# A change to a kernel

A Trainium2 kernel in raw Bass. Each change is traced through the code before it is run; then its result is given, and at the end why.

## The inputs

From the reference program:

~~~python
D_MODEL = 1024
BATCH = 1
SEQ = 512
DEPTH = 2
GRID_W = 64
CTX_LEN = 256
N_MIXERS = 4
N_PER_TYPE = tuple(len(range(m, DEPTH, N_MIXERS)) for m in range(N_MIXERS))
NORM_EPS = 1e-6
CHUNK = 64
HG_DK = 128
HG_HEADS = D_MODEL // HG_DK
HG_DV = D_MODEL // HG_HEADS
HG_WIDTH = HG_HEADS * HG_DK
AT_HD = 64
AT_HEADS = D_MODEL // AT_HD
AT_KV_HEADS = AT_HEADS // 4
AT_GROUP = AT_HEADS // AT_KV_HEADS
AT_Q_DIM = AT_HEADS * AT_HD
AT_KV_DIM = AT_KV_HEADS * AT_HD
AT_QKV_DIM = AT_Q_DIM + 2 * AT_KV_DIM
AT_WINDOW = 128
AT_BLOCK = 128
ROPE_BASE = 10000.0
AXIS_DIM = AT_HD // 2
RT_DK = 256
RT_HEADS = D_MODEL // RT_DK
RT_DV = 2 * RT_DK
RT_QK_DIM = RT_HEADS * RT_DK
RT_V_DIM = RT_HEADS * RT_DV
RT_IN_DIM = 2 * RT_QK_DIM + 2 * RT_V_DIM
RW_HEAD = 64
RW_HEADS = D_MODEL // RW_HEAD
RW_DECAY_LORA = max(32, int(round(1.8 * D_MODEL ** 0.5 / 32)) * 32)
RW_AAA_LORA = max(32, int(round(1.8 * D_MODEL ** 0.5 / 32)) * 32)
RW_GN_EPS = 64e-5
D_FF = 2816
F32 = jnp.float32
~~~

The reference program's inputs, by name, type and shape:

~~~text
x: float32 [1, 512, 1024]
c: float32 [1, 1024]
ctx: float32 [1, 256, 1024]
c_ctx: float32 [1024]
ada_w: float32 [2, 1024, 6144]
ada_b: float32 [2, 6144]
norm1_g: float32 [2, 1024]
norm2_g: float32 [2, 1024]
ffn_w_up: float32 [2, 1024, 5632]
ffn_conv_w: float32 [2, 3, 3, 2816]
ffn_conv_b: float32 [2, 2816]
ffn_w_down: float32 [2, 2816, 1024]
hg_w_in: float32 [1, 1024, 5120]
hg_lb_logits: float32 [3, 1024]
hg_norm_g: float32 [1, 128]
hg_w_out: float32 [1, 1024, 1024]
at_w_qkv: float32 [1, 1024, 1536]
at_b_qkv: float32 [1, 1536]
at_sink: float32 [1, 16]
at_w_out: float32 [1, 1024, 1024]
rt_w_in: float32 [0, 1024, 6144]
rt_decay_exp: float32 [0, 2, 4]
rt_w_out: float32 [0, 2048, 1024]
rw_mix: float32 [0, 6, 1024]
rw_w_rkv: float32 [0, 3, 1024, 1024]
rw_w0: float32 [0, 2, 1024]
rw_w1: float32 [0, 2, 1024, 64]
rw_w2: float32 [0, 2, 64, 1024]
rw_a0: float32 [0, 2, 1024]
rw_a1: float32 [0, 2, 1024, 64]
rw_a2: float32 [0, 2, 64, 1024]
rw_g1: float32 [0, 1024, 160]
rw_g2: float32 [0, 160, 1024]
rw_k_k: float32 [0, 1024]
rw_k_a: float32 [0, 1024]
rw_r_k: float32 [0, 16, 64]
rw_ln_w: float32 [0, 1024]
rw_ln_b: float32 [0, 1024]
rw_w_out: float32 [0, 1024, 1024]
final_norm_g: float32 [1024]
~~~

## The kernel

This version passes the check below. Parts that the changes do not touch are left out, as marked.

~~~python
from contextlib import ExitStack
import concourse.bass as bass
from concourse import mybir
F32 = mybir.dt.float32
F32R = mybir.dt.float32r
BF16 = mybir.dt.bfloat16
U8 = mybir.dt.uint8
ALU = mybir.AluOpType
ACT = mybir.ActivationFunctionType
AX = mybir.AxisListType
P = 128
D = 1024
KC = D // P
CTX, LAT = 256, 512
TOK = CTX + LAT
NCH = TOK // P
CCH = CTX // P
FF = 2816
FC = FF // P
GROUPS = (8, 8, 6)
HEADS = 8
GRID_H, GRID_W = LAT // 64, 64
EPS = 1e-6
LEVELS = 7
AT_SCALE = 64 ** -0.5
FWD = list(range(NCH))
BWD = list(range(CCH - 1, -1, -1)) + list(range(NCH - 1, CCH - 1, -1))
assert sum(GROUPS) == FC
PC0, PL0, PE0 = 512 - CTX, 512, 512 + LAT
HG0, HG1 = 128, 128 + TOK
HG_HALVES = [(slice(HG0, 512), slice(0, 384)), (slice(512, HG1), slice(384, TOK))]
T_HG, T_HGO = 0, 5 * HEADS
T_FF0 = T_HGO + KC
FF_TILES = 2 * FC + len(GROUPS) * KC
T_AT = T_FF0 + FF_TILES
T_ATO = T_AT + 12
T_FF1 = T_ATO + KC
TILES = T_FF1 + FF_TILES
ADA_GROUPS = 24
ADA_FIRST = 4
NB = 3
AHEAD = 2
SH1, SC1, G1, SH2, SC2, G2 = range(6)
SMALL = {}
# ... lines 45 to 49 left out
NSMALL = _at
class Tally:
    def __init__(self, base=0):
        self.n = base
    def add(self, n=1):
        self.n += n
        return self
    def now(self, back=0):
        return self.n - back
    def some(self, back=0):
        return self.n - back > 0
    def times(self, m, plus):
        return m * self.n + plus
    def half(self, back=0, unit=1):
        return unit * ((self.n - back + 1) // 2)
def trunk(nc, small_in, x_in, ada_in, w_in, ident_in, masks_in, rope_in, rot_in, tri_in, out):
    ctx = ExitStack()
    with ctx:
        def sb(name, shape, dt=F32, scope=ctx):
            return scope.enter_context(nc.sbuf_tensor(name, shape, dt))
        def sem(name):
            return ctx.enter_context(nc.semaphore(name))
        X = sb("X", [P, KC, TOK])
        with ExitStack() as s:
            PT = [[sb(f"PT{i}{b}", [P, 4, 4, P], F32, s) for b in range(2)] for i in range(2)]
            PT5 = [sb(f"PT5{i}", [P, 4, 2, P], F32, s) for i in range(2)]
            PB = [sb(f"PB{i}", [P, 5 * P + 1], F32, s) for i in range(3)]
        HH = sb("HH", [P, KC, TOK], F32R)
        HL = sb("HL", [P, KC, TOK], F32R)
        Y = sb("Y", [P, KC, TOK])
        with ExitStack() as s:
            WR = [sb(f"WR{i}", [P, KC, P], F32, s) for i in range(NB)]
        WL = [sb(f"WL{i}", [P, KC, P], F32R) for i in range(NB)]
        WH = [sb(f"WH{i}", [P, KC, P], F32R) for i in range(NB)]
# ... lines 84 to 86 left out
        AR = [sb(f"ada_raw{i}", [P, 2, 512]) for i in range(4)]
# ... lines 88 to 90 left out
        sqrt_set = sb("sqrt_set", [P, 1])
        masks = sb("masks", [P, LEVELS + 1, P], U8)
        small = sb("small", [P, NSMALL])
        sig_c = sb("sig_c", [P, KC, 2])
# ... lines 95 to 104 left out
        def part(name):
            a, b = SMALL[name]
            return small[:, a:b]
# ... lines 108 to 117 left out
        with ExitStack() as s:
            FD = [sb(f"FD{i}", [P, 2, TOK], F32, s) for i in range(2)]
            KK = [sb(f"KK{i}", [P, 2, TOK], F32, s) for i in range(2)]
            QQ = [sb(f"QQ{i}", [P, 2, TOK], F32, s) for i in range(2)]
            Q = sb("Q", [P, TOK], F32, s)
            VT = sb("VT", [P, TOK], F32, s)
            V = sb("V", [P, TOK], F32, s)
            RF = sb("RF", [P, TOK], F32, s)
            RB = sb("RB", [P, TOK], F32, s)
            PS = sb("PS", [P, TOK], F32, s)
            SF = sb("SF", [P, NCH - 1, P], F32, s)
            SB = sb("SB", [P, NCH - 1, P], F32, s)
            KL = [sb(f"KL{i}", [P, TOK], F32, s) for i in range(2)]
        with ExitStack() as s:
            GH = sb("GH", [P, max(GROUPS), TOK], F32R, s)
            GL = sb("GL", [P, max(GROUPS), TOK], F32R, s)
            UW = (GRID_H + 2) * (GRID_W + 2)
            UP = [sb(f"UP{i}", [P, UW + CTX + 2], F32, s) for i in range(2)]
            ACC = [sb(f"ACC{i}", [P, TOK], F32, s) for i in range(2)]
            row2 = sb("row2", [P, 512], F32, s)
        with ExitStack() as s:
            KH = [sb(f"KH{i}", [P, TOK], F32R, s) for i in range(2)]
            KO = [sb(f"KO{i}", [P, TOK], F32R, s) for i in range(2)]
            QH = [sb(f"QH{i}", [P, 4, LAT], F32R, s) for i in range(2)]
            QO = [sb(f"QO{i}", [P, 4, LAT], F32R, s) for i in range(2)]
            AVT = sb("AVT", [P, TOK], F32, s)
            AV = [sb(f"AV{i}", [P, NCH, P], F32, s) for i in range(2)]
            KX = sb("KX", [P, CTX], F32, s)
            RAW = [sb(f"RAW{i}", [P, LAT], F32, s) for i in range(2)]
            ROT = sb("ROT", [P, LAT], F32, s)
# ... lines 148 to 155 left out
        SLOT = [ctx.enter_context(nc.psum_tensor(f"slot{i}", [P, 1024], F32)) for i in range(2)]
        MA = ctx.enter_context(nc.psum_tensor("MA", [P, 1024], F32))
        MB = ctx.enter_context(nc.psum_tensor("MB", [P, 1024], F32))
        LAT_SLOTS = [t[:, a:a + LAT] for t in (SLOT[0], SLOT[1], MA) for a in (0, 512)]
        NS = len(LAT_SLOTS)
        mask_stage = Y[:, 6:8, :].rearrange("p c t -> p (c t)")[:, 0:(LEVELS + 1) * P]
        SQ = [Y[:, 0, :], Y[:, 1, :]]
        SSQ = Y[:, 2, :]
        NT = [Y[:, 3, :], Y[:, 4, :]]
# ... lines 165 to 199 left out
        BACK, FORE = 0, 1
        def ada_row(n):
            return row0 if n < ADA_FIRST else RB if n < ADA_FIRST + HEADS else row2
        def of_level(t, at, tokens, s):
            whole = t[:, :, :]
            return bass.AP(whole.tensor, whole.offset + at, [list(whole.ap[0]), [2 * s, tokens // (2 * s)], [TOK + s, 2], [1, s]])
        def half(t, plane, s, which):
            return t[:, plane, :].rearrange("p (n two s) -> p n two s", two=2, s=s)[:, :, which, :]
        def total(t, plane, s, which):
            return half(t, plane, s, which)[:, :, 0:1]
        def spread_totals(t, plane, s, which):
            return total(t, plane, s, which).to_broadcast([P, TOK // (2 * s), s])
        def padded(u):
            return u[:, 0:UW].rearrange("p (h w) -> p h w", w=GRID_W + 2), u[:, UW:]
        def window(bi):
            first = max(bi - 1, 0)
            return first, min(bi + 1, LAT // P - 1) - first + 1
        UNITS = [(i, bi, r, half) for i in range(2) for bi in range(LAT // P) for r in range(4) for half in range(2)]
        PAIRS = len(UNITS) // 2
        BLOCKS = PAIRS // 4
        LEAD = 2
        NPB = len(PB)
        def chunks(u):
            return 2 + window(UNITS[u][1])[1]
        def fifths(u):
            return sum(1 for j in range(0, u, 4) if chunks(j) == 5)
        def spans(layer_tokens):
            lat = (slice(PL0, PE0), slice(CTX, TOK), 0)
            return [(slice(PC0, PL0), slice(0, CTX), 1), lat] if layer_tokens == TOK else [lat]
        def pieces_after():
            after, n, t = {}, 4 * ADA_FIRST, 5
# ... lines 231 to 245 left out
        PIECES = pieces_after()
# ... lines 247 to 258 left out
            def load_piece(n):
                i = n - 4 * ADA_FIRST
                if i >= 4:
                    sp.wait_ge(pair_used, i // 2 - 1)
                sp.dma_start(AR[i % 4][:, :, :], ada_in[n].rearrange("p (f o) -> p f o", f=2)).then_inc(piece_in[i % 4], 16)
# ... lines 264 to 282 left out
            def split_heads():
                pool.wait_ge(tile_done, T_HGO)
                for h in range(HEADS - 1):
                    pool.wait_ge(y_ready, h + 1)
                    pool.tensor_scalar(HH[:, h, :], Y[:, h, :], 1.0, 0.0, ALU.mult, ALU.add).then_inc(early_hi, 1)
                    pool.wait_ge(early_hi, h + 1)
                    pool.tensor_tensor(HL[:, h, :], Y[:, h, :], HH[:, h, :].bitcast(F32), ALU.subtract).then_inc(early_lo, 1)
            split_heads()
            def sink_columns():
                pool.wait_ge(nsink_ready, 1)
                for u in range(len(UNITS)):
                    i, bi, r, part = UNITS[u]
                    hd, n = i * 8 + part * 4 + r, chunks(u)
                    if u >= NPB:
                        pool.wait_ge(p_turned, u - NPB + 1)
                    pool.tensor_scalar(PB[u % NPB][:, n * P:n * P + 1], nsink[:, hd:hd + 1], 1.0, 0.0, ALU.mult, ALU.add).then_inc(sink_col, 1)
                    if u >= 3:
                        scaled_probs(u - 3)
                for u in range(len(UNITS) - 3, len(UNITS)):
                    scaled_probs(u)
            def scaled_probs(u):
                n = chunks(u) * P
                pool.wait_ge(rden_ready, u + 1)
                pool.tensor_scalar(PB[u % NPB][:, 0:n], PB[u % NPB][:, 0:n], rden[u % 4][:, :], 1.0, ALU.mult, ALU.mult).then_inc(probs_scaled, 1)
# ... lines 307 to 309 left out
        def _(pe):
            mm = nc.tensor.matmul
            turn = nc.tensor.transpose
            tile, rows, pieces, stats, sums, parts = Tally(), Tally(), Tally(), Tally(), Tally(), Tally()
            def chunk(c):
                return slice(PC0 + c * P, PC0 + (c + 1) * P)
            def begin_tile(s):
                assert tile.now() % 2 == s
                tile.add()
                pe.wait_ge(w_split, tile.now())
                if tile.some(2):
                    pe.wait_ge(evacuated[s], tile.half(2))
            def products(s, half, k, hi, lo, kn=KC, hg=False):
                po, to = HG_HALVES[half] if hg else spans(TOK)[half][:2]
                w = tile.now(1) if (tile.now(1)) % 2 == s else tile.now(2)
                mm(SLOT[s][:, po], WH[w % NB][:, k, :], hi[:, k, to], start=(k == 0), stop=False)
                mm(SLOT[s][:, po], WH[w % NB][:, k, :], lo[:, k, to], start=False, stop=False)
                last = mm(SLOT[s][:, po], WL[w % NB][:, k, :], hi[:, k, to], start=False, stop=(k == kn - 1))
                if half == 1 and k == kn - 1:
                    last.then_inc(tile_done, 1)
            def both_halves(s, k, hi, lo, kn=KC):
                w = tile.now(1) if (tile.now(1)) % 2 == s else tile.now(2)
                for part, (wt, x) in enumerate(((WH, hi), (WH, lo), (WL, hi))):
                    for po, to, _ in spans(TOK):
                        last = mm(SLOT[s][:, po], wt[w % NB][:, k, :], x[:, k, to], start=(k == 0 and part == 0), stop=(k == kn - 1 and part == 2))
                if k == kn - 1:
                    last.then_inc(tile_done, 1)
            def half_tile(s, half, hi, lo, kn=KC, hg=False):
                for k in range(kn):
                    products(s, half, k, hi, lo, kn, hg)
            def first_tiles(tokens, tokens1=None, hg=False):
                for s in range(2):
                    begin_tile(s)
                done = parts.now()
                parts.add(KC)
                for k in range(KC):
                    pe.wait_ge(lo_ready, done + k + 1)
                    for s in range(2):
                        for half in range(2) if (tokens, tokens1 or tokens)[s] == TOK else (1,):
                            products(s, half, k, HH, HL, hg=hg)
            def full_tile(s, tokens, hi, lo, kn=KC, hg=False):
                begin_tile(s)
                if tokens == TOK and not hg:
                    for k in range(kn):
                        both_halves(s, k, hi, lo, kn)
                    return
                if tokens == TOK:
                    half_tile(s, 0, hi, lo, kn, hg)
                half_tile(s, 1, hi, lo, kn, hg)
            def third_tile(tokens, hg=False):
                begin_tile(0)
                for k in range(KC):
                    if tokens == TOK and not hg:
                        both_halves(0, k, HH, HL)
                    else:
                        for half in range(2) if tokens == TOK else (1,):
                            products(0, half, k, HH, HL, hg=hg)
            def more_tiles(pairs, tokens, hi, lo, kn=KC):
                for _ in range(pairs):
                    full_tile(0, tokens, hi, lo, kn)
                    full_tile(1, tokens, hi, lo, kn)
            def ada_turn():
                pe.wait_ge(ada_copied, rows.now())
                if rows.some(1):
                    pe.wait_ge(ada_ready, rows.now(1))
                for m in range(4):
                    last = mm(MB[:, 512 + 2 * m:514 + 2 * m], ada_row(rows.now(1))[:, m * P:(m + 1) * P], fold[:, :], start=True, stop=True)
                last.then_inc(ada_turned, 1)
            def ada_products(src, k):
                for f in range(4):
                    c = 2 * k + f
                    last = mm(MB[32 * f:32 * f + 32, 0:512], silu_w[:, c, :], src(f), start=(k == 0), stop=(k == 2))
                return last
            def ada_pair(k):
                i = pieces.now()
                pieces.add(2)
                for j in range(i, i + 2):
                    pe.wait_ge(piece_in[j % 4], 16 * (j // 4 + 1))
                ada_products(lambda f: AR[(i + f // 2) % 4][:, f % 2, :], k).then_inc(pair_used, 1)
                if k == 2:
                    rows.add()
            def ada_tiles(trips, tokens, hi, lo, kn=KC):
                for _ in range(trips):
                    for j in range(4):
                        begin_tile(j % 2)
                        for k in range(kn):
                            both_halves(j % 2, k, hi, lo, kn)
                            if j % 2 and k == 3:
                                ada_pair(j - 1)
                    ada_turn()
            def token_sums(src, first, dst=MA):
                stats.add()
                for c in range(first, NCH):
                    last = mm(dst[:, c:c + 1], src[:, c * P:(c + 1) * P], ones[:, :], start=True, stop=True)
                last.then_inc(ss_ready, 1)
            def spread(first):
                pe.wait_ge(rstd_ready, stats.now())
                for c in range(first, NCH):
                    last = mm(MB[:, chunk(c)], rstd6[:, c:c + 1].to_broadcast([P, P]), ident[:, :], start=True, stop=True)
                last.then_inc(rstd_spread, 1)
            def keep_busy(n):
                for _ in range(n):
                    mm(MA[:, 512:768], ident[:, :], small[:, 0:256], start=True, stop=True)
            def norm_pe(first, more=True):
                sums.add(KC - 1)
                if more:
                    keep_busy(6)
                pe.wait_ge(sq_added, sums.now())
                pe.wait_ge(ada_ready, rows.now())
                token_sums(SSQ, first)
                if more:
                    keep_busy(1)
                spread(first)
                if more:
                    keep_busy(7)
            pe.wait_ge(silu_ready, 1)
            for g in range(ADA_FIRST):
                pe.wait_ge(ada0_in[g], 16 if g else 64)
                for k in (0, 2):
                    if g == 0:
                        last = ada_products(lambda f: AR[k + f // 2][:, f % 2, :], k)
                    else:
                        last = ada_products(lambda f: AD0[:, 4 * g - 4 + k + f // 2, f % 2, :], k)
                last.then_inc(ada0_used, 1)
                rows.add()
                if g == 0:
                    pe.wait_ge(fold_ready, 1)
                ada_turn()
                if g == ADA_FIRST - 2:
                    sums.add(KC - 1)
                    pe.wait_ge(sq_added, sums.now())
                    token_sums(SSQ, 0)
            pe.wait_ge(ada_ready, rows.now())
            spread(0)
            level, head, scored, mixed = Tally(), Tally(), Tally(), Tally()
            def level_scores(b, n):
                if n != 0:
                    level.add()
                    pe.wait_ge(level_ready, level.now())
                if n >= 0:
                    mixed.add()
                    pe.wait_ge(keys_mixed, mixed.now())
                if scored.some(0):
                    pe.wait_ge(scores_read, scored.now())
                scored.add()
                for c in range(NCH):
                    t = slice(c * P, (c + 1) * P)
                    if n < 0:
                        last = mm(MA[:, chunk(c)], KL[1][:, t], Q[:, t], start=True, stop=True)
                    else:
                        last = mm(MA[:, chunk(c)], KL[n % 2][:, t], of_level(QQ[b], c * P, P, 2 ** n), start=True, stop=True)
                last.then_inc(scores_done, 1)
            def value_turn(b):
                for c in range(NCH):
                    last = turn(MB[:, chunk(c)], VT[:, c * P:(c + 1) * P], ident[:, :])
                last.then_inc(v_turned, 1)
            def key_value(b):
                pe.wait_ge(kq_final, head.now())
                pe.wait_ge(ada_ready, rows.now())
                pe.wait_ge(v_ready, head.now())
                for plane, dst in ((0, MB), (1, MA)):
                    if dst is MA:
                        pe.wait_ge(scores_read, scored.now())
                    for c in range(NCH):
                        last = turn(dst[:, chunk(c)], KK[b][:, plane, c * P:(c + 1) * P], ident[:, :])
                    last.then_inc(k_turned, 1)
                for n, (kt, dst, order) in enumerate(((RF, MB, FWD), (RB, MA, BWD))):
                    pe.wait_ge(kt_ready, head.times(2, n - 1))
                    for c in order[:-1]:
                        t = slice(c * P, (c + 1) * P)
                        last = mm(dst[:, chunk(c)], kt[:, t], V[:, t], start=True, stop=True)
                    last.then_inc(kv_done, 1)
            def outputs(b):
                pe.wait_ge(states_ready, head.times(2, 0))
                for c in range(NCH):
                    t = slice(c * P, (c + 1) * P)
                    f, k = FWD.index(c), BWD.index(c)
                    last = mm(MB[:, chunk(c)], V[:, t], PS[:, t], start=True, stop=(f == 0 and k == 0))
                    if f > 0:
                        last = mm(MB[:, chunk(c)], SF[:, f - 1, :], QQ[b][:, FORE, t], start=False, stop=(k == 0))
                    if k > 0:
                        last = mm(MB[:, chunk(c)], SB[:, k - 1, :], QQ[b][:, BACK, t], start=False, stop=True)
                last.then_inc(o_done, 1)
            def head_sums():
                pe.wait_ge(o_squared, head.now())
                pe.wait_ge(o_evac, head.now())
                token_sums(RF, 0, MB)
            def head_spread():
                spread(0)
            def head_step(b, parity, tail=True, project=True):
                def between(n):
                    if tail and n == 0:
                        key_value(1 - b)
                    if tail and n == 1:
                        outputs(1 - b)
                    if n == 2:
# ... lines 506 to 525 left out
                for n in range(10):
                    if project:
                        s = (parity + n // 2) % 2
                        if n % 2 == 0:
                            begin_tile(s)
                        half_tile(s, n % 2, HH, HL, hg=True)
                    elif 2 <= n < HEADS + 1:
                        pe.wait_ge(early_lo, n - 1)
                        head_products(n - 2)
                    between(n)
            def head_products(k):
                for s in range(2):
                    for half in range(2):
                        products(s, half, k, HH, HL)
            first_tiles(TOK, hg=True)
            third_tile(TOK, hg=True)
            for j in range(3, 5):
                full_tile(j % 2, TOK, HH, HL, hg=True)
            head_step(0, 1, tail=False)
            for _ in range(3):
# ... lines 546 to 561 left out
            def feed_forward():
                gated.add(2)
                for g, n in enumerate(GROUPS):
# ... lines 565 to 577 left out
                    if g < 2:
                        ada_tiles(1, TOK, GH, GL, n)
                        more_tiles(1, TOK, GH, GL, n)
                    else:
                        more_tiles(KC // 2 - 1, TOK, GH, GL, n)
            norm_pe(0)
# ... lines 584 to 586 left out
            def value_turns(dst):
                for c in range(NCH):
                    last = turn(dst[:, chunk(c)], AVT[:, c * P:(c + 1) * P], ident[:, :])
                last.then_inc(v_turned, 1)
            def at_projections():
                first_tiles(TOK, LAT)
                third_tile(LAT)
                full_tile(1, LAT, HH, HL)
                full_tile(0, LAT, HH, HL)
                full_tile(1, TOK, HH, HL)
                full_tile(0, TOK, HH, HL)
                pe.wait_ge(evacuated[1], tile.half(1))
                value_turns(MB)
                for j in range(4):
                    full_tile((j + 1) % 2, LAT, HH, HL)
                full_tile(1, TOK, HH, HL)
            def at_scores_of(k):
# ... lines 604 to 607 left out
                first, n = window(bi)
                q = slice(bi * P, (bi + 1) * P)
                lat = slice(CTX + first * P, CTX + (first + n) * P)
                for po, to in ((slice(PC0, PL0), slice(0, CTX)), (slice(PL0, PL0 + n * P), lat)):
                    for e, (a, b) in enumerate(((QH, KH), (QH, KO), (QO, KH))):
                        for part, S in enumerate((MB, MA)):
                            hp = slice(64 * part, 64 * part + 64)
                            last = mm(S[:, po], a[i][hp, r, q], b[i][hp, to], start=(e == 0), stop=(e == 2))
                last.then_inc(at_scores, 2)
            def at_turn(u):
# ... lines 618 to 623 left out
                if chunks(u) == 5:
                    if u % 4 == 0 and fifths(u):
                        pe.wait_ge(last_ready, fifths(u))
                    at = (2 * (r % 2) + part) * P
                    last = turn(SLOT[1][:, at:at + P], PB[u % NPB][:, 4 * P:5 * P], ident[:, :])
                last.then_inc(p_turned, 1)
            def at_values(v, cs):
                i, bi, _, _ = UNITS[8 * v]
                first, n = window(bi)
                at = [0, 1] + [CCH + first + j for j in range(n)]
                if cs[0] == 0:
                    pe.wait_ge(pt_ready, 8 * v + 8)
# ... lines 636 to 639 left out
                for c in cs:
                    for part in range(2):
                        hp = slice(64 * part, 64 * part + 64)
                        probs = PT[v % 2][part][:, c, :, :] if c < 4 else PT5[v % 2][:, :, part, :]
                        last = mm(SLOT[1][hp, 512:1024], AV[i][:, at[c], hp], probs, start=(c == 0), stop=(c == n + 1))
                if cs[-1] == n + 1:
                    last.then_inc(pv_done, 1)
# ... lines 647 to 671 left out
            def lat_begin():
                tile.add()
                pe.wait_ge(w_split, tile.now())
                f = lat.now()
                lat.add()
                if f >= NS:
                    pe.wait_ge(slot_free[f % NS], f // NS)
                return f, tile.now(1)
            def lat_products(opened, k, kn, hi, lo):
                f, w = opened
                dst, t = LAT_SLOTS[f % NS], slice(CTX, TOK)
                mm(dst, WH[w % NB][:, k, :], hi[:, k, t], start=(k == 0), stop=False)
                mm(dst, WH[w % NB][:, k, :], lo[:, k, t], start=False, stop=False)
                last = mm(dst, WL[w % NB][:, k, :], hi[:, k, t], start=False, stop=(k == kn - 1))
                if k == kn - 1:
                    last.then_inc(tile_done, 1)
# ... lines 688 to 720 left out
        def _(act):
# ... lines 722 to 725 left out
            def split_high(last):
                while high.now() <= min(last, TILES - 1):
                    t = high.now()
                    act.wait_ge(w_in_done[t % NB], 16 * (t // NB + 1))
                    go(WH[t % NB][:, :, :], WR[t % NB][:, :, :], ACT.Copy).then_inc(w_hi_done, 1)
                    high.add()
            def next_tile():
                split_high(tile.now() + AHEAD)
                tile.add()
                act.wait_ge(tile_done, tile.now())
# ... lines 736 to 739 left out
            def skip_tiles(n):
                split_high(tile.now() + n - 1 + AHEAD)
                tile.add(n)
            def token_std(scale, first, src=MA):
                stats.add()
                act.wait_ge(ss_ready, stats.now())
                go(std6[:, first:NCH], src[:, first:NCH], ACT.Sqrt, bias=eps_t[:, :], scale=scale).then_inc(std_ready, 1)
            def square(c, t):
                if c >= 2:
                    act.wait_ge(sq_added, added.now() + max(1, c - 2))
                go(SQ[c % 2][:, t], X[:, c, t], ACT.Square).then_inc(sq_ready, 1)
            def norm_act(tokens, shift, tiles=None, early=False, ring=None):
                t = slice(TOK - tokens, TOK)
                for c in range(KC if tiles is not None else 0):
                    if c == 1:
                        go(sqrt_set[:, :], eps_t[:, :], ACT.Sqrt)
                    if tiles is not None:
                        split_high(tiles + c + AHEAD)
                        if ring is None:
                            act.wait_ge(evacuated[c % 2], tiles // 2 + c // 2 + 1)
                        else:
                            act.wait_ge(slot_free[(ring + c) % NS], (ring + c) // NS + 1)
                    square(c, t)
# ... lines 763 to 769 left out
                for c in range(KC):
# ... lines 771 to 773 left out
                    act.wait_ge(normed, norms.now())
                    for _, to, v in spans(tokens):
                        last = go(HH[:, c, to], NT[c % 2][:, to], ACT.Identity, bias=ada[:, shift + c, v:v + 1])
                    last.then_inc(hi_ready, 1)
            def ada_copy():
                rows.add()
                act.wait_ge(pair_used, rows.times(2, -2 * ADA_FIRST))
                go(ada_row(rows.now(1))[:, 0:512], MB[:, 0:512], ACT.Copy).then_inc(ada_copied, 1)
            rows = Tally(ADA_FIRST)
            def mixer_hi(tokens, first=0):
                t = slice(TOK - tokens, TOK)
                for c in range(first, KC):
                    go(HH[:, c, t], Y[:, c, t], ACT.Copy).then_inc(hi_ready, 1)
            head = Tally()
            def decays(b, plane, s):
                next_tile()
                go(FD[b][:, plane, :], SLOT[s][:, HG0:HG1], ACT.Sigmoid)
                go(KK[b][:, 1 - plane, :], SLOT[s][:, HG0:HG1], ACT.Sigmoid, scale=-1.0).then_inc(evacuated[s], 1)
            def query(s, h):
                next_tile()
                go(Q[:, :], SLOT[s][:, HG0:HG1], ACT.Copy, scale=oml[:, h:h + 1]).then_inc(evacuated[s], 1)
            mixes, scores = Tally(), Tally()
            def mix_keys(b, n):
                s = 2 ** n
                mixes.add()
                if n:
                    act.wait_ge(keys_ready, mixes.now(1))
                if n or scores.some():
                    act.wait_ge(scores_done, scores.times(LEVELS + 1, n))
                for plane in range(2):
                    k = KL[n % 2][:, :].rearrange("p (n two s) -> p n two s", two=2, s=s)[:, :, plane, :]
                    last = go(k, half(KK[b], plane, s, plane), ACT.Copy)
                last.then_inc(keys_mixed, 1)
            def values(s):
                next_tile()
                go(VT[:, :], SLOT[s][:, HG0:HG1], ACT.Copy).then_inc(evacuated[s], 1)
            def gate(s, h):
                next_tile()
                go(Y[:, h, :], SLOT[s][:, HG0:HG1], ACT.Sigmoid).then_inc(gate_sig, 1)
            def value_copy(b):
                act.wait_ge(v_turned, head.now())
                go(V[:, :], MB[:, PC0:PE0], ACT.Copy).then_inc(v_ready, 1)
            def key_copies():
                for n, (dst, src) in enumerate(((RF, MB), (RB, MA))):
                    act.wait_ge(k_turned, head.times(2, n - 1))
                    go(dst[:, :], src[:, PC0:PE0], ACT.Copy).then_inc(kt_ready, 1)
            def output_copies():
                act.wait_ge(o_done, head.now())
                go(RF[:, :], MB[:, PC0:PE0], ACT.Square).then_inc(o_squared, 1)
                go(V[:, :], MB[:, PC0:PE0], ACT.Copy, scale=hgn).then_inc(o_evac, 1)
            def head_step(b, parity, h, tail=True, project=True):
                s = parity
                mix_keys(b, 0)
# ... lines 827 to 856 left out
            for c in range(KC):
                square(c, slice(0, TOK))
            added.add(KC - 1)
            for g in range(ADA_FIRST):
# ... lines 861 to 864 left out
            split_high(1)
            norm_act(TOK, SH1 * KC, early=True)
            decays(0, FORE, 0)
            decays(0, BACK, 1)
# ... lines 869 to 882 left out
            def feed_forward(tokens):
                freed.add(2)
                def body(i, adds):
                    for b in range(2):
# ... lines 887 to 893 left out
                        if tokens == TOK:
                            go(cx[:, 1:1 + CTX], SLOT[0][:, PC0:PL0], ACT.Copy)
                        t0 = TOK - tokens
                        go(ACC[b][:, t0:TOK], SLOT[0][:, PE0 - tokens:PE0], ACT.Identity, scale=cw[b][:, 4:5], bias=cw[b][:, 9:10]).then_inc(evacuated[0], 1)
# ... lines 898 to 914 left out
            def lat_feed_forward():
# ... lines 916 to 932 left out
                def gate_chunk(i, b, back):
                    f = lat.now(1 + 2 * back)
                    act.wait_ge(conv_done, conv_n.now(back))
                    go(ACC[b][:, CTX:TOK], ACC[b][:, CTX:TOK], ACT.Gelu).then_inc(gelu_done, 1)
                    act.wait_ge(slot_free[f % NS], f // NS + 1)
                    go(GH[:, i, CTX:TOK], ACC[b][:, CTX:TOK], ACT.Copy).then_inc(g_hi, 1)
                for g, n in enumerate(GROUPS):
# ... lines 940 to 946 left out
                    if g < len(GROUPS) - 1:
                        skip_tiles(KC)
                    else:
                        tile.add(KC)
            conv_n, freed = Tally(), Tally()
# ... lines 952 to 955 left out
            def raw(s, j):
                if j % 6 > 0:
                    next_tile()
                n = j - j // 6
                if n >= 2:
                    act.wait_ge(roped, n - 1)
                go(RAW[n % 2][:, :], SLOT[s][:, PL0:PE0], ACT.Identity, bias=bqkv[:, j:j + 1]).then_inc(evacuated[s], 1)
            def rounded(i, j):
                act.wait_ge(rope_sum, 5 * i + j + 1)
                dst = KH[i][:, CTX:TOK] if j == 0 else QH[i][:, j - 1, :]
                go(dst, RAW[(5 * i + j) % 2][:, :], ACT.Copy).then_inc(rope_hi, 1)
            def value_copy_at(i, src):
                vals.add()
                act.wait_ge(v_turned, vals.now())
                go(AV[i][:, :, :], src[:, PC0:PE0].rearrange("p (c f) -> p c f", f=P), ACT.Copy).then_inc(v_ready, 1)
            def projected(i):
                next_tile()
                if i == 1:
                    act.wait_ge(roped, 1)
                go(KX[:, :], SLOT[0][:, PC0:PL0], ACT.Identity, bias=bqkv[:, i * 6:i * 6 + 1])
                raw(0, i * 6)
                if i == 1:
# ... lines 978 to 981 left out
                next_tile()
                go(AVT[:, :], SLOT[1][:, PC0:PE0], ACT.Identity, bias=bqkv[:, i * 6 + 5:i * 6 + 6]).then_inc(evacuated[1], 1)
                rounded(i, 4)
            def at_exp(u):
                n = chunks(u) * P + 1
                act.wait_ge(row_max, u + 1)
                act.wait_ge(sink_col, u + 1)
                go(PB[u % NPB][:, 0:n], PB[u % NPB][:, 0:n], ACT.Exp, scale=-1.0, bias=nmax[u % 4][:, :], accum_out=den[u % 4][:, :]).then_inc(probs_ready, 1)
            def at_copy(u):
                _, _, r, part = UNITS[u]
                v = u // 8
                act.wait_ge(p_turned, u + 1)
                if v >= 2 and u % 8 == 0:
                    act.wait_ge(pv_done, v - 1)
                go(PT[v % 2][part][:, :, r, :], SLOT[0][:, 512 * part:512 * part + 512].rearrange("p (c q) -> p c q", q=P), ACT.Copy).then_inc(pt_ready, 1)
                if chunks(u) == 5 and u % 4 == 3:
                    go(PT5[v % 2][:, r - 1:r + 1, :, :], SLOT[1][:, 0:512].rearrange("p (r h q) -> p r h q", r=2, h=2), ACT.Copy).then_inc(last_ready, 1)
            def attention():
                at_exp(0)
                at_exp(1)
                value_copy_at(1, SLOT[0])
                for u in range(2, 2 * LEAD):
                    at_exp(u)
                for k in range(PAIRS):
                    at_copy(2 * k)
                    at_copy(2 * k + 1)
                    for u in range(2 * k + 2 * LEAD, min(2 * k + 2 * LEAD + 2, len(UNITS))):
                        at_exp(u)
# ... lines 1010 to 1019 left out
        def _(dve):
# ... lines 1021 to 1024 left out
            def split_low(last):
                while low.now() <= min(last, TILES - 1):
                    t = low.now()
                    dve.wait_ge(w_hi_done, t + 1)
                    tt(WL[t % NB][:, :, :], WR[t % NB][:, :, :], WH[t % NB][:, :, :].bitcast(F32), ALU.subtract).then_inc(w_split, 1)
                    low.add()
            def mark(ins):
                steps.add()
                ins.then_inc(dve_step, 1)
            def settle():
                dve.wait_ge(dve_step, steps.now())
            def link(ins):
                mark(ins)
                settle()
# ... lines 1039 to 1057 left out
            def ada_add(j):
                dve.wait_ge(ada_turned, rows.now())
                tt(ada[:, j:j + 4, :], MB[:, 512:520].rearrange("p (m v) -> p m v", v=2),
                   ada_b[:, j:j + 4].unsqueeze(2).to_broadcast([P, 4, 2]), ALU.add).then_inc(ada_ready, 1)
            def add_square(c, tokens):
                t = slice(TOK - tokens, TOK)
                if c == 0:
                    return
                dve.wait_ge(sq_ready, squares.now() + c + 1)
                if c > 1:
                    dve.wait_ge(sq_added, added.now())
                added.add()
                tt(SSQ[:, t], SQ[0][:, t] if c == 1 else SSQ[:, t], SQ[c % 2][:, t], ALU.add).then_inc(sq_added, 1)
            def token_rstd(first):
                stats.add()
                dve.wait_ge(std_ready, stats.now())
                nc.vector.reciprocal(rstd6[:, first:NCH], std6[:, first:NCH]).then_inc(rstd_ready, 1)
# ... lines 1075 to 1085 left out
            def norm_dve(tokens, gain, scale, shift, early=False):
                t = slice(TOK - tokens, TOK)
                squares.add(KC)
                if scale is not None:
# ... lines 1090 to 1099 left out
                def scaled(c):
                    if c >= 2:
                        dve.wait_ge(lo_ready, lows + c - 1)
                    for po, to, v in spans(tokens):
                        last = stt(NT[c % 2][:, to], X[:, c, to], coef[:, c, v:v + 1], MB[:, po], ALU.mult, ALU.mult)
                    last.then_inc(normed, 1)
                def low(c):
                    his.add()
                    dve.wait_ge(hi_ready, his.now())
                    for _, to, v in spans(tokens):
                        last = stt(HL[:, c, to], NT[c % 2][:, to], ada[:, shift + c, v:v + 1], HH[:, c, to].bitcast(F32), ALU.add, ALU.subtract)
                    last.then_inc(lo_ready, 1)
                scaled(0)
# ... lines 1113 to 1120 left out
            def mixer_lo(tokens, first=0):
                t = slice(TOK - tokens, TOK)
                for c in range(first, KC):
                    his.add()
                    dve.wait_ge(hi_ready, his.now())
                    tt(HL[:, c, t], Y[:, c, t], HH[:, c, t].bitcast(F32), ALU.subtract).then_inc(lo_ready, 1)
            def residual(tokens, gate):
                for c in range(KC):
                    split_low(tile.now() + AHEAD)
                    tile.add()
                    dve.wait_ge(tile_done, tile.now())
                    for po, to, v in spans(tokens):
                        last = stt(X[:, c, to], SLOT[c % 2][:, po], ada[:, gate + c, v:v + 1], X[:, c, to], ALU.mult, ALU.add)
                    last.then_inc(evacuated[c % 2], 1)
            def last_residual(tokens, gate):
                for c in range(KC):
                    split_low(tile.now() + AHEAD)
                    tile.add()
                    dve.wait_ge(tile_done, tile.now())
                    for po, to, v in spans(tokens):
                        last = stt(X[:, c, to], SLOT[c % 2][:, po], ada[:, gate + c, v:v + 1], X[:, c, to], ALU.mult, ALU.add)
                    last.then_inc(evacuated[c % 2], 1)
                    if c > 0:
                        add_square(c - 1, tokens)
                add_square(KC - 1, tokens)
            head, level = Tally(), Tally()
            def forget(b, parity, h):
                tile.add(2)
                dve.wait_ge(evacuated[parity], tile.half())
                tile.add()
                dve.wait_ge(evacuated[1 - parity], tile.half())
                tile.add(2)
                f = FD[b][:, :, :].rearrange("p d t -> p (d t)")
                link(ts(f, f, oml[:, h:h + 1], lbv[:, h:h + 1], ALU.mult, ALU.add))
            def decayed_queries(b):
                mark(tt(QQ[b][:, :, :], Q[:, :].unsqueeze(1).to_broadcast([P, 2, TOK]), FD[b][:, :, :], ALU.mult))
            def diagonal(b):
                level.add()
                tt(KL[1][:, :], KK[b][:, 0, :], KK[b][:, 1, :], ALU.add).then_inc(level_ready, 1)
            def merge_keys(b, n):
                s = 2 ** n
                settle()
                mixed.add()
                dve.wait_ge(keys_mixed, mixed.now())
                k, f = KK[b], FD[b]
                tt(half(k, 0, s, 0), half(k, 0, s, 0), spread_totals(f, FORE, s, 1), ALU.mult)
                last = tt(half(k, 1, s, 1), half(k, 1, s, 1), spread_totals(f, BACK, s, 0), ALU.mult)
                last.then_inc(keys_ready, 1)
            mixed = Tally()
            def merge_queries(b, n, done):
                s = 2 ** n
                dve.wait_ge(scores_done, done)
                q, f = QQ[b], FD[b]
                tt(half(q, FORE, s, 1), half(q, FORE, s, 1), spread_totals(f, FORE, s, 0), ALU.mult)
                last = tt(half(q, BACK, s, 0), half(q, BACK, s, 0), spread_totals(f, BACK, s, 1), ALU.mult)
                if n < LEVELS - 1:
                    level.add()
                    last.then_inc(level_ready, 1)
                else:
                    last.then_inc(kq_final, 1)
            def merge_totals(b, n):
                if n < LEVELS - 1:
                    dve.wait_ge(level_ready, level.now())
                else:
                    dve.wait_ge(kq_final, head.now())
                s = 2 ** n
                for plane in (FORE, BACK):
                    mark(tt(total(FD[b], plane, s, 0), total(FD[b], plane, s, 0), total(FD[b], plane, s, 1), ALU.mult))
            taken = Tally()
            def take(n):
                taken.add()
                dve.wait_ge(scores_done, taken.now())
                if taken.some(1):
                    dve.wait_ge(scores_read, taken.now(1))
                for c in range(2):
                    t = slice(c * TOK // 2, (c + 1) * TOK // 2)
                    last = nc.vector.copy_predicated(
                        PS[:, t].rearrange("p (c t) -> p c t", t=P), masks[:, n:n + 1, :].to_broadcast([P, NCH // 2, P]),
                        MA[:, PC0 + t.start:PC0 + t.stop].rearrange("p (c t) -> p c t", t=P))
                last.then_inc(scores_read, 1)
            def states(b):
                settle()
                for n, (st, plane, src, order) in enumerate(((SF, FORE, MB, FWD), (SB, BACK, MA, BWD))):
                    dve.wait_ge(kv_done, head.times(2, n - 1))
                    for j, c in enumerate(order[:-1]):
                        kv = src[:, PC0 + c * P:PC0 + (c + 1) * P]
                        if j == 0:
                            ins = cp(st[:, 0, :], kv)
                        else:
                            ins = stt(st[:, j, :], st[:, j - 1, :], FD[b][:, plane, c * P:c * P + 1], kv, ALU.mult, ALU.add)
                        if j < NCH - 2:
                            link(ins)
                    ins.then_inc(states_ready, 1)
            def head_out(h):
                dve.wait_ge(rstd_spread, stats.now())
                link(tt(V[:, :], V[:, :], MB[:, PC0:PE0], ALU.mult))
                y = Y[:, h:h + 1, :].rearrange("p o t -> p (o t)")
                tt(y, y, V[:, :], ALU.mult).then_inc(y_ready, 1)
            def gate(s, h):
                dve.wait_ge(gate_sig, gates.add().now())
                y = Y[:, h:h + 1, :].rearrange("p o t -> p (o t)")
                tt(y, y, SLOT[s][:, HG0:HG1], ALU.mult).then_inc(evacuated[s], 1)
            gates = Tally()
            def head_step(b, parity, h, j0, tail=True, project=True):
                forget(b, parity, h)
                first = tile.now()
# ... lines 1227 to 1234 left out
                head.add()
                take(LEVELS)
                for n in range(LEVELS):
                    merge_keys(b, n)
                    if tail and n == 0:
# ... lines 1240 to 1243 left out
                    if project and n in (0, 2, 3, 4):
                        split_low(first + (3 if n == 0 else n + 2))
                rows.add()
                ada_add(j0)
                if project:
                    gate(parity, h + 1)
            norm_dve(TOK, norm_g[0][:, 0, :], SC1 * KC, SH1 * KC, early=True)
            dve.wait_ge(masks_in_done, 16)
            mark(cp(masks[:, :, :].rearrange("p n t -> p (n t)"), mask_stage))
# ... lines 1253 to 1268 left out
            def feed_forward(tokens):
# ... lines 1270 to 1274 left out
                def body(i, adds, col=None):
                    for b in range(2):
# ... lines 1277 to 1285 left out
                        for j, k in enumerate(taps):
# ... lines 1287 to 1293 left out
                            if j < len(taps) - 1:
                                link(ins)
                            else:
                                ins.then_inc(conv_done, 1)
                        tile.add()
# ... lines 1299 to 1325 left out
                def gate_mult(b, back):
                    f = lat.now(1 + 2 * back)
                    dve.wait_ge(gelu_done, conv_n.now(back))
                    dve.wait_ge(tile_done, tile.now(2 * back))
                    tt(ACC[b][:, CTX:TOK], ACC[b][:, CTX:TOK], LAT_SLOTS[f % NS], ALU.mult).then_inc(slot_free[f % NS], 1)
                def gate_low(i, b, back):
                    dve.wait_ge(g_hi, conv_n.now(back))
                    tt(GL[:, i, CTX:TOK], ACC[b][:, CTX:TOK], GH[:, i, CTX:TOK].bitcast(F32), ALU.subtract).then_inc(g_lo, 1)
# ... lines 1334 to 1393 left out
            SWAP = [(p + 16) % 32 for p in range(32)]
            def rope_sums(n):
                b = n % 2
                i, j = n // 5, n % 5
                dve.wait_ge(evacuated[j % 2], (T_AT + 6 * i + j) // 2 + 1)
                link(nc.vector.stream_shuffle(ROT[:, :], RAW[b][:, :], SWAP))
                mark(tt(RAW[b][:, :], RAW[b][:, :], rope[:, 0, :], ALU.mult))
                mark(tt(ROT[:, :], ROT[:, :], rope[:, 1, :], ALU.mult))
                settle()
                tt(RAW[b][:, :], RAW[b][:, :], ROT[:, :], ALU.add).then_inc(rope_sum, 1)
            def rope_low(n):
                i, j = n // 5, n % 5
                hi, lo = (KH[i][:, CTX:TOK], KO[i][:, CTX:TOK]) if j == 0 else (QH[i][:, j - 1, :], QO[i][:, j - 1, :])
                dve.wait_ge(rope_hi, n + 1)
                tt(lo, RAW[n % 2][:, :], hi.bitcast(F32), ALU.subtract).then_inc(roped, 1)
# ... lines 1409 to 1421 left out
            def edges(bi):
                at = 5 if bi == 0 else 0
                return edge[:, at * P:(at + 2 + window(bi)[1]) * P]
            def masked_max(u):
                i, bi, r, part = UNITS[u]
                hd, n = i * 8 + part * 4 + r, chunks(u)
                dve.wait_ge(at_scores, u + 1 + (u + 1) % 2)
                if u >= NPB:
                    dve.wait_ge(p_turned, u - NPB + 1)
                if u >= 4:
                    dve.wait_ge(probs_ready, u - 3)
                nc.vector.tensor_tensor_reduce(PB[u % NPB][:, 0:n * P], (MB, MA)[part][:, PC0:PC0 + n * P], edges(bi), -AT_SCALE,
                                               nsink[:, hd:hd + 1], ALU.add, ALU.min, nmax[u % 4][:, :]).then_inc(row_max, 1)
            def inverse_sum(u):
                dve.wait_ge(probs_ready, u + 1)
                if u >= 4:
                    dve.wait_ge(probs_scaled, u - 3)
                nc.vector.reciprocal(rden[u % 4][:, :], den[u % 4][:, :]).then_inc(rden_ready, 1)
            def at_evac(v):
                i, bi, _, _ = UNITS[8 * v]
                dve.wait_ge(pv_done, v + 1)
                cp(Y[:, i * 4:i * 4 + 4, CTX + bi * P:CTX + (bi + 1) * P], SLOT[1][:, 512:1024].rearrange("p (r q) -> p r q", q=P)).then_inc(at_out, 1)
# ... lines 1444 to 1464 left out
def kernel(**inputs):
# ... lines 1466 to 1471 left out
    def cols(v):
        return np.ascontiguousarray(v.reshape(-1, P).T)
    def tiles(w):
        k, n = w.shape
        if k < D:
            w = np.concatenate([w, np.zeros((D - k, n), w.dtype)])
        return w.reshape(KC, P, n // P, P).transpose(2, 1, 0, 3)
# ... lines 1479 to 1489 left out
    def feed(layer):
        up, down = a["ffn_w_up"][layer], a["ffn_w_down"][layer]
        u, v = tiles(up[:, :FF]), tiles(up[:, FF:])
        out, at = [], 0
        for n in GROUPS:
            for c in range(at, at + n):
                out += [u[c:c + 1], v[c:c + 1]]
            out.append(tiles(down[at * P:(at + n) * P]))
            at += n
        return out
# ... lines 1500 to 1527 left out
    rope = np.stack([np.tile(np.cos(ang).T, (2, 1)), np.tile(np.sin(ang).T, (2, 1))], axis=1).astype(f)
# ... lines 1529 to 1542 left out
    aps = [nc.dram_tensor(f"in_{n}", v.shape, mybir.dt.from_np(v.dtype), kind="ExternalInput").ap() for n, v in arrays.items()]
    out = nc.dram_tensor("out", (P, KC, LAT), F32, kind="ExternalOutput").ap()
# ... lines 1545 to 1549 left out
~~~

## The check

Each version is built for the chip and then run in the instruction-level simulator with its race detector on. The run must end, and the outputs must be finite and agree with the reference within bounds. A version can fail by a data race, a semaphore race, a deadlock, NaN or inf, wrong values, a read of memory that it has not written, or a refusal by the build. The simulator fills memory that was never written with NaN and refuses most reads of bytes that still belong to an earlier tile.

## Change 1, to the kernel above

~~~diff
--- before.py
+++ after.py
@@ -452,12 +452,19 @@
                 if scored.some(0):
                     pe.wait_ge(scores_read, scored.now())
                 scored.add()
+                keys = KL[1] if n < 0 else KL[n % 2]
+                w = 64 if n == 6 else 32
                 for c in range(NCH):
-                    t = slice(c * P, (c + 1) * P)
-                    if n < 0:
-                        last = mm(MA[:, chunk(c)], KL[1][:, t], Q[:, t], start=True, stop=True)
-                    else:
-                        last = mm(MA[:, chunk(c)], KL[n % 2][:, t], of_level(QQ[b], c * P, P, 2 ** n), start=True, stop=True)
+                    for j in range(P // w):
+                        i = j ^ 1 if n >= 5 else j
+                        at = c * P + i * w
+                        if n < 0:
+                            queries = Q[:, at:at + w]
+                        elif n < 5:
+                            queries = of_level(QQ[b], at, w, 2 ** n)
+                        else:
+                            queries = QQ[b][:, i % 2, at:at + w]
+                        last = mm(MA[j * w:(j + 1) * w, PC0 + at:PC0 + at + w], keys[:, c * P + j * w:c * P + (j + 1) * w], queries, start=True, stop=True)
                 last.then_inc(scores_done, 1)
             def value_turn(b):
                 for c in range(NCH):
~~~

### Trace

1. The diff has one hunk, in `level_scores` on PE.
- It adds `keys` (KL[1] or KL[n % 2]) and `w` (64 for n == 6, otherwise 32).
- One 128x128 matmul per chunk becomes 128/w matmuls, each w key columns by w query columns.
- Each writes MA partitions j*w..(j+1)*w and columns PC0 + at .. + w. Queries come from Q, `of_level`, or a plain slice of QQ plane i % 2.
- Semaphores are untouched: `scores_done` is still incremented once, after the loops.

2. Indices for n = -1. Here w = 32, j = 0..3 and i = j, so at = c*128 + 32j.
- First trip (c=0, j=0): keys KL[1][:, 0:32], queries Q[:, 0:32], output MA[0:32, 256:288].
- Middle (c=2, j=1): at = 288, output MA[32:64, 544:576].
- Last (c=5, j=3): at = 736, keys 736:768, output MA[96:128, 992:1024].

`chunk(c)` starts at PC0 + c*P, so key row and query column land where the old product put them. The diagonal lies in these blocks.

3. Indices for n = 0..4. Could `of_level(QQ[b], at, w, 2 ** n)` leave its row or take the wrong plane? It gives dims [2s, 32/(2s)], [768+s, 2], [1, s].
- n=0: 16 x 2 x 1 = 32 elements, alternating plane 0 at offset 0 and plane 1 at offset 769.
- n=4: 1 x 2 x 16 = 32 elements: plane 0 at at..at+15, plane 1 at at+16..at+31.
- The last at = 736 with s=16 ends at 736 + 784 + 15 = 1535, the last element of a 2*768 row.

at is a multiple of 32, hence of 2s, so phase and plane agree with the old 128-token pattern. A pair that first splits at level n ≤ 4 shares a 2s group of at most 32 tokens, so it lies in a diagonal block.

4. Indices for n = 5 and 6. Is the crossing right?
- n=5: w = 32, (j,i) = (0,1), (1,0), (2,3), (3,2). The old pattern had s = 32: tokens 0..31 of a 64 group from plane 0, 32..63 from plane 1. Block i = 1 is the second half and i % 2 = 1; i = 2 begins a group and takes plane 0. For c=0, j=0, keys 0:32 meet QQ plane 1 tokens 32:64, in MA[0:32, 288:320].
- n=6: w = 64, (0,1) and (1,0). The last trip (c=5, j=1, i=0) has at = 640, keys 704:768, plane 0 tokens 640:704, output MA[64:128, 896:960].

Both crossing quadrants are written, for both directions. With diagonal and levels together, every (key, query) pair of a chunk is computed at its own level: the formulas cover what a highest-differing-bit mask selects. The mask contents come from an input built in left-out lines.

5. Operand legality.
- K is 128 partitions, so one row tile. Output starts are 0, 32, 64, 96 with M = 32, or 0, 64 with M = 64. The Trainium skill's TensorE page ties the column tile to the output's start partition at 32 multiples.
- `ada_products` uses `MB[32 * f:32 * f + 32, 0:512]` with F32 moving data up to f = 3; `at_values` uses 64-partition outputs with F32 AV. Both forms are built already.
- Columns: PC0 = 256 and blocks of 32 or 64 on multiples of their width never straddle column 512, so no output crosses a bank.
- KL, Q and QQ are F32 throughout, so no dtype changes.

6. Accumulation bits. Each matmul has start=True, stop=True. Could a later block's start erase an earlier one in the same bank and quadrant? The PSUM page says first_mm clears the bits, not the data. No block is accumulated onto afterwards, so the earlier data stays.

7. Ordering. PE waits `scores_read` before the first write, and `last.then_inc(scores_done, 1)` sits on the last of 24 matmuls (12 at n=6). The skill states matmuls complete in program order, so the count implies all blocks landed and all KL, Q and QQ reads ended. DVE `take` waits `scores_done` at its tally, then increments `scores_read` on its second copy. ACT `mix_keys` waits `scores_done` before rewriting KL; DVE `merge_queries` waits it before changing QQ. The totals stay one per call. As for a bank conflict among column tiles, the skill says different column tiles may access one bank at the same time, and only row tiles may not; the row tile is single here.

8. Coverage against the reader. `take(n)` reads all of MA[:, 256:1024] on all 128 partitions, through `copy_predicated`, while only blocks are now written. What lies in the rest?
- From the second score onward, diagonal blocks are fresh and the other bytes hold either older scores or what was there at the start. Masked-out positions are not copied into PS, so older values do no harm.
- Level 5 takes fresh off-diagonal 32-blocks, level 6 fresh 64-quadrants.
- The first take follows n = -1 of the first head. The printed PE code before it writes MA only through `token_sums(SSQ, 0)`, columns 0:6; `keep_busy` belongs to the later `norm_pe`, and `head_step(0, 1, tail=False)` skips `key_value`, which would fill MA. So on the printed lines, off-block bytes such as MA[32:64, 256:288] may still be the NaN fill when first read.

Do they reach a result? The level mask selects only the diagonal there. The NaN is the source of a predicated copy with a false predicate, so PS keeps its old value. n = 5 first writes its own blocks before its mask selects them, and n = 6 likewise. No NaN enters PS by this route.

9. Is the read itself refused? MA is one permanent PSUM tensor, so no earlier tile owns the bytes. Whether the simulator counts a predicated-out source element as a read of unwritten memory is not printed, and the Trainium skill does not say. A fill of MA could also be in the left-out setup lines. This remains the one open risk.

10. Later uses of MA. `key_value` plane 1 writes whole chunks with `turn`, and its products use start=True for five of six chunks. `states` reads just those five, `order[:-1]`. Neither relies on the score blocks being full.

11. Forecast. Indices, planes, bank bounds, column tiles and semaphores all close. The riskiest access is the first `take(LEVELS)` reading MA bytes outside the new blocks; the predicate in `copy_predicated` keeps them out of PS. A pass is expected, with a read of unwritten PSUM as the leading way to fail.

Verdict before the run: it passes the check (chance of passing: 69 in 100).

### Result

The version read memory that it had not written, or went out of bounds.

~~~text
RuntimeError: Attempt to read data for psum tensor MA (id: 3) accessed memory that's partially uninitialized
~~~

## Trying a fix

Step 8 names the bytes and step 9 the risk: the first `take(LEVELS)` reads `MA[:, 256:1024]`, while change 1's 32-wide blocks leave `MA[32:64, 256:288]` unwritten. The false predicate does not excuse the read, so the first score must write whole chunks.

~~~diff
--- before.py
+++ after.py
@@ -454,5 +454,5 @@
                 scored.add()
                 keys = KL[1] if n < 0 else KL[n % 2]
-                w = 64 if n == 6 else 32
+                w = P if scored.now() == 1 else 64 if n == 6 else 32
                 for c in range(NCH):
                     for j in range(P // w):
~~~

The first call has n = -1, so `w = P` gives one 128-by-128 product per chunk, with j = i = 0, inside one bank. It fills `MA[:, 256:1024]` with finite data before the first read; later calls keep the blocks. Semaphore counts are unchanged. The remaining risk is a value or race fault in the levels 0 to 6 blocks that this error hid, which the trace's index counts make unlikely. Chance of passing: 89 in 100.

The patched version passed the check.

The run confirms that whole chunks on the first score end the error; the patched version was not run on a chip. It cures the unwritten read and gives up the blocks for that one score. "must write whole chunks" is too strong: a fill of `MA` before the first `take` would also supply the bytes. That the first call has n = -1 rests on left-out call sites; the printed `take(LEVELS)` supports it.

## Why change 1 failed

The check decides the case: a read of unwritten memory fails by itself, whatever the mask of `copy_predicated` selects. Before the change, the full-chunk `mm(MA[:, chunk(c)], KL[1][:, t], Q[:, t], ...)` wrote all 128 partitions first.

On a chip the unselected bytes would not enter `PS`, by the predicate's meaning; not run. The Trainium skill's PSUM page says that unwritten bytes of a cleared region keep their old data.

The trace in hindsight. Step 8 asked too narrow a question, and step 9 left the deciding one open. Step 8 closed the exact place with "No NaN enters PS by this route". That tested the value copied, while the check forbids the read. Step 8 also named the later off-block bytes only as "older scores or what was there at the start": between heads `key_value` fills MA with key transposes and key-value products. That slip did not cause the failure.

Step 9 left this as "not printed", although the check lists "a read of memory that it has not written" as a failure in itself, apart from NaN. The operand of `copy_predicated` is `MA[:, PC0 + t.start:PC0 + t.stop]`, with all 128 partitions. Comparing that operand with the blocks, and with the earlier writes of `MA` that step 8 lists, pointed to the failure. The idea of a fill in left-out setup lines had no printed support.

Step 11 then ranked a pass above it. The index counts of steps 2 to 4 and the 24 and 12 matmuls of step 7 hold, and the patched version keeps those blocks for every score after the first.

To carry over. When a change writes only parts of a tensor in SBUF or PSUM that a later instruction reads beyond those parts, check that every byte of the read operand was written before the first read, even where a predicate discards the element.
